# Two transformer layers: differential attention, latent attention, gated FFN, in split float32

A Trainium2 kernel in Tile, and a series of changes to it. Each change is traced through the code, then its result is given.

Each float32 operand is split into a high part on ScalarE and a low part on VectorE or GpSimd, and `mm3` adds three TensorE products of the parts in PSUM. Layer 0 runs differential attention and layer 1 latent attention; `project_first` and `project_rest` apply the output projection, and `up` and `down` compute the FFN from sums and differences of matrix blocks. SBUF is divided into named places (`s`, `u`, `h`), each a tag with one slot, which `Ring` hands out; PSUM has two `S` slots, three `b` slots and one `u` slot. Data dependences between different engines are ordered by generated semaphores, and a tile gets its slot only when every access to the tile that held that slot before is done. From `project_rest` until `up` closes it in the last step of the `FIRST` loop, a `manual_schedule` region keeps PE, DVE and Pool in the written order.

## The inputs

The reference program's inputs, by name, type and shape:

~~~text
x: float32 [1, 1024, 1024]
attn_norm_g: float32 [2, 1024]
ffn_norm_g: float32 [2, 1024]
da_w_qkv: float32 [1, 1024, 3072]
da_lam_q1: float32 [1, 64]
da_lam_k1: float32 [1, 64]
da_lam_q2: float32 [1, 64]
da_lam_k2: float32 [1, 64]
da_subln_g: float32 [1, 128]
da_w_o: float32 [1, 1024, 1024]
mla_w_in: float32 [1, 1024, 672]
mla_q_norm_g: float32 [1, 384]
mla_kv_norm_g: float32 [1, 256]
mla_w_uq: float32 [1, 384, 1536]
mla_w_ukv: float32 [1, 256, 2048]
mla_w_o: float32 [1, 1024, 1024]
ffn_w_up: float32 [2, 1024, 5632]
ffn_conv_w: float32 [2, 3, 5632]
ffn_conv_b: float32 [2, 5632]
ffn_w_down: float32 [2, 2816, 1024]
final_norm_g: float32 [1024]
~~~

## The kernel

This version passes the check below. Parts that the changes do not touch are left out, as marked.

~~~python
from contextlib import ExitStack
from types import SimpleNamespace
import numpy as np
import concourse.bass as bass
import concourse.tile as tile
from concourse import mybir
from concourse.masks import make_identity
F32 = mybir.dt.float32
F32R = mybir.dt.float32r
AF = mybir.ActivationFunctionType
ALU = mybir.AluOpType
AX = mybir.AxisListType
PSUM = bass.MemoryType.PSUM
DRAM = bass.MemoryType.DRAM
P = 128
S = 1024
D = 1024
NT = S // P
KD = D // P
EPS = 1e-6
NEG = -3.0e38
DA_HEADS = 8
DA_ROT = 16
LAMBDA_INIT = 0.8 - 0.6 * float(np.exp(-0.3 * 0))
MLA_HEADS = 16
Q_RANK = 384
KV_RANK = 256
MLA_ROPE = 32
MLA_SCALE = (64 + 32) ** -0.5
FFN = 2816
NF = FFN // P
def blocks(n, step=512):
    return [(a, min(step, n - a)) for a in range(0, n, step)]
class Ring:
    def __init__(self, k, *places):
        self.k, self.places, self.n = k, places, 0
    def __call__(self, shape, dt=F32):
# ... lines 38 to 40 left out
class Trunk:
    def __init__(self, tc, ctx, a):
        self.tc, self.nc, self.ctx, self.a = tc, tc.nc, ctx, a
        pool = lambda name, **kw: ctx.enter_context(tc.tile_pool(name=name, bufs=1, **kw))
# ... lines 45 to 53 left out
    def name(self, s):
        self.n += 1
        return f"{s}_{self.n}"
    def t(self, pool, tag, shape, bufs, dt=F32):
        return pool.tile(shape, dt, tag=tag, bufs=bufs, name=self.name(tag))
    def at(self, place, shape, dt=F32):
        if isinstance(place, str):
            return self.t(self.mem, place, shape, 1, dt)
        if callable(place):
            place = place()
        size = int(np.prod(shape[1:]))
        piece = place[: shape[0], :size]
        if dt != F32:
            piece = piece.bitcast(dt)
        if len(shape) == 3:
            piece = piece.rearrange("p (a b) -> p a b", b=shape[2])
        return piece
    def ring(self, *places):
        return Ring(self, *places)
    def cut(self, place, size=1024):
        tile = self.at(place, [P, 2048])
        return [tile[:, i : i + size] for i in range(0, 2048, size)]
    def pieces(self, place, size=1024):
        cut = []
        def piece(i):
            if not cut:
                tile = self.at(place, [P, 2 * size])
                cut.extend(tile[:, x : x + size] for x in (0, size))
            return cut[i]
        return [lambda: piece(0), lambda: piece(1)]
    def stat(self, w=1):
        return self.t(self.sm, f"st{w}", [P, w], 16)
    def big(self):
        return self.t(self.ps, "S", [P, 1024], 2)
    def bank(self, tag="b"):
        return self.t(self.ps, tag, [P, 512], 1 if tag == "u" else 3)
    def mm3(self, out, lh, ll, rh, rl, first, last, onto=False):
        mm = self.nc.tensor.matmul
        mm(out, lh, rl, start=first, stop=False, skip_group_check=onto)
        mm(out, lh, rh, start=False, stop=False, skip_group_check=onto)
        mm(out, ll, rh, start=False, stop=last, skip_group_check=onto)
    def hi(self, out, src, eng=None):
        if eng is self.nc.vector:
            eng.tensor_copy(out, src)
        else:
            self.nc.scalar.copy(out, src)
    def lo(self, out, src, hi, eng=None):
        (eng or self.nc.vector).tensor_sub(out, src, hi.bitcast(F32))
    def fetch(self, src, w):
        raw = self.raw([P, w])
        self.nc.sync.dma_start(raw, src)
        return raw
    def split(self, place, raw, eng=None):
        w = self.at(place, [P, 2, raw.shape[-1]], F32R)
        self.hi(w[:, 0, :], raw)
        self.lo(w[:, 1, :], raw, w[:, 0, :], eng or self.nc.gpsimd)
        return w[:, 0, :], w[:, 1, :]
    def scale(self, x, s, eng):
        if eng == "A":
            self.nc.scalar.mul(x, x, s)
        else:
            self.nc.gpsimd.tensor_mul(x, x, s.to_broadcast(list(x.shape)))
    def rstd(self, x, junk, n):
        return self.root(self.squares(x, junk), n)
    def squares(self, x, junk):
        s = self.stat()
        self.nc.scalar.activation(junk, x, AF.Square, accum_out=s)
        return s
    def root(self, s, n):
        nc, r = self.nc, self.stat()
        nc.vector.tensor_scalar(s, s, 1.0 / n, EPS, ALU.mult, ALU.add)
# ... lines 125 to 143 left out
    def gain(self, place, src):
        g = self.at(place, [P, src.shape[-1]])
        self.nc.sync.dma_start(g, src.partition_broadcast(P))
        return g
    def constants(self):
        nc, a = self.nc, self.a
        c = lambda name, shape, dt=F32: self.const.tile(shape, dt, name=name, tag=name)
# ... lines 151 to 162 left out
    def load_constants(self):
# ... lines 164 to 177 left out
        nc.vector.tensor_scalar_add(self.neglam, self.neglam, -LAMBDA_INIT)
    def rope(self, ring, acc, cos, sin, half_rot, rows=P):
        nc = self.nc
        r, sw = ring([P, 512]), ring([P, 512])
        swap = [i + half_rot if i < half_rot else i - half_rot if i < 2 * half_rot else i for i in range(32)]
        nc.vector.stream_shuffle(sw[:rows], acc[:rows], swap)
        nc.vector.tensor_mul(r[:rows], acc[:rows], cos[:rows])
        nc.gpsimd.tensor_mul(sw[:rows], sw[:rows], sin[:rows])
        nc.gpsimd.tensor_add(r[:rows], r[:rows], sw[:rows])
        return r
    def turn(self, ring, p, probs):
        out = []
        for g in range(p + 1):
            ps = self.bank()
            which = [(0, 0), (0, 1), (1, 0), (1, 1)] if g < p else [(0, 0), (0, 1), (1, 1)]
            for j, (kb, t) in enumerate(which):
                k = (2 * g + kb) * P
                self.nc.tensor.transpose(ps[:, j * P : (j + 1) * P], probs[t][:, k : k + P], self.ident)
            m = len(which) * P
            x = ring([P, 2, 512], F32R)
            h, l = x[:, 0, :], x[:, 1, :]
            self.hi(h[:, :m], ps[:, :m])
            self.lo(l[:, :m], ps[:, :m], h[:, :m])
            out.append((h, l))
        return out
# ... lines 203 to 208 left out
    @staticmethod
    def run(gen, n=None):
        while gen and (n is None or n > 0):
            try:
                next(gen[0])
            except StopIteration:
                gen.pop(0)
                continue
            if n is not None:
                n -= 1
    def steps(self, attend, units, prepare, n):
        steps = []
        for t in range(n + 2):
# ... lines 222 to 244 left out
    def diff_attention(self, o_d, prefetch):
        nc, a = self.nc, self.a
        H = [[[self.at(f"s{4 * half + 2 * part + g}", [P, 4, 512], F32R) for g in range(2)] for half in range(2)] for part in range(2)]
# ... lines 248 to 250 left out
        R = SimpleNamespace(
            k=self.ring("u0", "u1", "u2"), qh=self.ring("u3", "u4"), v=self.ring("u5", "u6", "u7"),
            P=self.ring("u8", "u9", "u10", "u11", "u12"), pT=self.ring("u13", "u14", "u15"),
# ... lines 254 to 308 left out
        self.run([unit(0, 2, 0)])
        def prepare(t):
            h, p = divmod(t, 4)
            if p == 0:
                split_w(h + 1, 1)
                fetch_w(h + 1, 0)
            if p == 1:
                split_w(h + 1, 0)
                fetch_w(h + 1, 2)
            if p == 2:
                split_w(h + 1, 2)
            if p == 3:
                fetch_w(h + 2, 1)
            if h + 1 == DA_HEADS:
                prefetch()
        def units(t):
            h, p = divmod(t, 4)
            todo = [[(h, 1, 1), (h, 2, 1)], [(h, 0, 1), (h + 1, 1, 0)], [(h + 1, 0, 0)], [(h + 1, 2, 0)]][p]
            return [unit(*u) for u in todo if u[0] < DA_HEADS]
        self.steps(lambda t: DaStep(self, R, *divmod(t, 4), heads, o_d), units, prepare, 4 * DA_HEADS)
    def da_unit(self, R, H, W, which, half, hd, tab):
        nc = self.nc
        acc = self.bank("u")
# ... lines 332 to 359 left out
    PAIRS = [(q, q + 4) for q in range(4)]
    def project(self, i, ks, W, o_d, os, raw):
        nc = self.nc
        s = slice(i * P, (i + 1) * P)
        o = raw([P, 4, P])
        nc.sync.dma_start(o, o_d[ks[0] : ks[0] + 4, :, s].rearrange("k p s -> p k s"))
        oh, ol = (os([P, 4, P], F32R) for _ in range(2))
        self.hi(oh, o)
        self.lo(ol, o, oh, nc.gpsimd)
        def into(y, b):
            for j, k in enumerate(ks):
                self.mm3(y, oh[:, j, :], ol[:, j, :], W[k][0][:, b : b + 512], W[k][1][:, b : b + 512], j == 0, j == 3)
        return into
    def project_first(self, W, o_d, os, x_src, at, early):
        nc = self.nc
        X = [None] * NT
        for q, pair in enumerate(self.PAIRS):
            for i in pair:
                X[i] = at(q, i)
                nc.sync.dma_start(X[i], x_src[i * P : (i + 1) * P, :])
                into = self.project(i, range(0, 4), W, o_d, os, self.raw)
                if q < early:
                    for b in (0, 512):
# ... lines 383 to 385 left out
                else:
                    y = self.big()
                    for b in (0, 512):
                        into(y[:, b : b + 512], b)
                    nc.vector.tensor_add(X[i], X[i], y)
        return X
    def project_rest(self, W, o_d, os, X, at, x_d, g, junk, places, short, long, spare):
        nc = self.nc
        T, raw, bank, lows, r = {}, {}, {}, {}, {}
        first, rest = slice(0, 512), slice(512, 1024)
        def parts_of(name, q):
            if name not in T:
                T[name] = [self.at(place, [P, 4, 512], F32R) for place in places[name]]
            return [x[:, :, q * P : (q + 1) * P] for x in T[name]]
        def turn(name, q, tag="b"):
            src = X[self.PAIRS[q][name in ("B12", "B22")]][:, rest if name in ("B21", "B22") else first]
            ps = bank[name, q] = self.bank(tag)
            for k in range(4):
                nc.tensor.transpose(ps[:, k * P : (k + 1) * P], src[:, k * P : (k + 1) * P], self.ident)
            if name == "B12":
                raw[name, q] = short([P, 512])
                nc.scalar.copy(raw[name, q], ps)
                return
            if (name, q) == ("B21", 2):
                raw[name, q] = self.at(spare, [P, 512])
                nc.scalar.copy(raw[name, q], ps)
                parts(name, q, gp)
                return
            v = ps.rearrange("p (k s) -> p k s", s=P)
            hi, lo = parts_of(name, q)
            self.hi(hi, v)
            lows[name, q] = lambda eng: self.lo(lo, v, hi, eng)
        def sub(name, q):
            x, y = {"T1": ("B12", "B11"), "T2": ("B22", "T1"), "T3": ("B22", "B12"), "T4": ("B21", "T2")}[name]
            x, y = (raw.get((z, q), bank.get((z, q))) for z in (x, y))
            raw[name, q] = (short if name == "T1" else long)([P, 512])
            nc.vector.tensor_sub(raw[name, q], x, y)
        def high(name, q):
            v = raw[name, q].rearrange("p (k s) -> p k s", s=P)
            hi, lo = parts_of(name, q)
            self.hi(hi, v)
            lows[name, q] = lambda eng: self.lo(lo, v, hi, eng)
        def low(name, q, eng=None):
            lows.pop((name, q))(eng)
        def parts(name, q, eng=None):
            high(name, q)
            low(name, q, eng)
        def add(i, y):
            x, X[i] = X[i], at(i, X[i])
            nc.vector.tensor_add(X[i], x, y)
            nc.sync.dma_start(x_d[i * P : (i + 1) * P, :], X[i])
            r[i] = self.squares(X[i], junk)
        def root(i):
            r[i] = self.root(r[i], D)
        def norm(i):
            nc.vector.scalar_tensor_tensor(X[i], X[i], r.pop(i), g, ALU.mult, ALU.mult)
        gp = nc.gpsimd
        tiles = [i for pair in self.PAIRS for i in pair]
        ready = self.project(tiles[0], range(4, 8), W, o_d, os, self.raw)
        region = self.tc.manual_schedule(engines={mybir.EngineType.PE, mybir.EngineType.DVE, mybir.EngineType.Pool})
        region.__enter__()
        for n, i in enumerate(tiles):
            into, y = ready, self.big()
            into(y[:, :512], 0)
            if n + 1 < NT:
                ready = self.project(tiles[n + 1], range(4, 8), W, o_d, os, self.raw)
            q = n // 2 - 1
            if n == 7:
                yield
                norm(tiles[n - 1])
            if n >= 2 and n % 2 == 0:
                turn("B11", q)
                low("B11", q)
                if q:
                    turn("B22", q - 1)
                    low("B22", q - 1)
                    sub("T2", q - 1)
                    sub("T3", q - 1)
            elif n >= 2:
                turn("B21", q, "b" if q == 2 else "u")
                turn("B12", q)
                if q < 2:
                    low("B21", q)
                sub("T1", q)
                high("T1", q)
                if q < 2:
                    low("T1", q, gp)
            into(y[:, 512:], 512)
            if 1 <= n < 7:
                norm(tiles[n - 1])
            if n >= 6:
                yield
            add(i, y)
            if n < NT - 1:
                if n >= 4 and n % 2 == 0:
                    sub("T4", q - 1)
                root(i)
        def run(*todo):
            def go():
                for f, *of in todo:
                    f(*of)
            return go
        none = lambda: None
        late = [
            (run((turn, "B22", 2)), run((low, "B22", 2), (low, "T1", 2))),
            (run((turn, "B11", 3)), run((low, "B11", 3), (root, 7), (sub, "T2", 2), (sub, "T3", 2), (norm, 7))),
            (none, run((parts, "T2", 0, gp), (parts, "T2", 1, gp))),
            (run((turn, "B21", 3)), run((low, "B21", 3))),
            (none, none),
            (run((turn, "B12", 3)), run((sub, "T1", 3), (parts, "T1", 3), (sub, "T4", 2))),
            (run((turn, "B22", 3)), run((low, "B22", 3), (sub, "T2", 3), (parts, "T2", 2), (parts, "T2", 3), (sub, "T3", 3), (parts, "T3", 0, gp), (parts, "T3", 1, gp))),
            (none, run((parts, "T3", 2), (sub, "T4", 3))),
            (none, run((parts, "T3", 3))),
            (none, run((parts, "T4", 0, gp), (parts, "T4", 1, gp))),
            (none, run((parts, "T4", 2))),
            (none, run((parts, "T4", 3))),
        ]
        yield T, late, region
    ORDER = [("A11", "B11"), ("S2", "T2"), ("S3", "T3"), ("S1", "T1"), ("A12", "B21"), ("A22", "T4"), ("S4", "B22")]
    ORDER0 = [("A11", "B11"), ("A12", "B21"), ("S1", "T1"), ("S4", "B22"), ("S2", "T2"), ("S3", "T3"), ("A22", "T4")]
    FIRST = [(j, slice(256 * half, 256 * half + 256)) for j, half in (
        (0, 0), (1, 0), (2, 0), (3, 0), (0, 1), (1, 1), (2, 1), (3, 1), (4, 0), (4, 1), (5, 0), (5, 1), (6, 0), (6, 1))]
    def up(self, layer, begun, pl, g_d, follow):
        nc, a = self.nc, self.a
        add = nc.vector.tensor_add
        next(begun)
        ring, sums, tmp, self.raw = self.ring(*pl.w), self.ring(*pl.sums), self.ring(*pl.tmp), self.ring(*pl.raw)
        order = lambda n: (self.ORDER if n >= 7 else self.ORDER0)[n % 7]
# ... lines 514 to 516 left out
        def fetch(f):
            if f < NF:
                raws[f] = [self.fetch(a["ffn_up"][layer, half * NF + f], D) for half in range(2)]
        def sum_of(f, name):
# ... lines 521 to 530 left out
            return made[f, name]
        def high(upto):
            while done.hi <= upto:
                n = done.hi
                done.hi += 1
                f = n // 7
                if f >= NF:
                    continue
                name = order(n)[0]
                gate, val = raws[f]
                src = {"A11": gate[:, first], "A12": gate[:, rest], "A22": val[:, rest]}.get(name)
                srcs[n] = sum_of(f, name) if src is None else src
                W[n] = ring([P, 2, 512], F32R)
                self.hi(W[n][:, 0, :], srcs[n])
        def low(upto, eng=None):
            while done.lo <= upto:
                n = done.lo
                done.lo += 1
                if n // 7 < NF:
                    self.lo(W[n][:, 1, :], srcs.pop(n), W[n][:, 0, :], eng)
        def prepare(upto):
            for n in range(done.hi, upto + 1):
                high(n)
                low(n, nc.gpsimd)
# ... lines 555 to 569 left out
            def silu():
                nc.scalar.activation(t[0], t[0], AF.Silu)
            def gated():
                nc.vector.tensor_mul(u[0], t[0], t[1])
            def store():
                nc.scalar.dma_start(g_d[f], u[0])
            return SimpleNamespace(base=base, tap=tap, silu=silu, gated=gated, store=store)
        fetch(0)
        prepare(1)
        next(begun)
        high(3)
        next(begun)
        low(3, nc.gpsimd)
        T, late, region = next(begun)
        for x in late.pop(0):
            x()
        ahead = [3, 3, 3, 3, 4, 5, 6, 7, 8, 8, 8, 9, 9, 10]
        one, two = self.big(), self.big()
        bank = dict(S1=one[:, first], S3=one[:, rest], A22=two[:, first], S4=two[:, rest], A12=two[:, first])
        outs = {}
        for j, cols in self.FIRST:
# ... lines 591 to 594 left out
            products(j, out[:, cols], cols)
            now, then = late.pop(0) if late else (lambda: None, lambda: None)
            if cols.stop == 512:
                if name == "A11":
                    u = gate, val = [self.at(place, [P, S]) for place in pl.u[:2]]
                    nc.scalar.copy(val[:, first], out)
                elif name == "S2":
                    add(gate[:, rest], out, val[:, first])
# ... lines 603 to 625 left out
        for f in range(1, NF):
            X = Y = Z = V = None
            u = gate, val = [self.at(place, [P, S]) for place in (pl.u[2:] if f % 2 else pl.u[:2])]
            for j in range(7):
                n = 7 * f + j
                if j == 0:
                    X = self.bank()
                elif j == 1:
                    Y = self.bank()
                elif j == 2:
                    two = self.big()
                    Z, V = two[:, first], two[:, rest]
# ... lines 638 to 682 left out
    DOWN = {"M5": ("S1", "T1"), "M1": ("A11", "B11"), "M3": ("S4", "B22"), "M2": ("A12", "B21"), "M7": ("S3", "T3"),
            "M6": ("S2", "T2"), "M4": ("A22", "T4")}
    GROUPS = [(range(1, 6), ("M5", "M1", "M3", "M2", "M7", "M6", "M4")), (range(6, 11), ("M5", "M1", "M3", "M2", "M6", "M7", "M4"))]
    ONTO = {"M3": "M5", "M2": "M1", "M4": "M7"}
    SUMMED = {"M5": "C22", "M1": "U", "M3": "C12", "M2": "C11", "M7": "C22", "M6": "U", "M4": "C21"}
    SUMS = {
# ... lines 689 to 692 left out
    LAST = (0, 2, 1, 3)
    LIE = {"A12": (0, 0), "B21": (0, 1), "B12": (1, 0), "B22": (1, 1), "A21": (2, 0), "B11": (2, 1), "A11": (3, 0), "A22": (3, 1)}
    LIE2 = {"A21": "A12", "A22": "A21", "B12": "B22", "B11": "A11", "A11": "B12", "A12": "A22", "B22": "B21", "B21": "B11"}
    NEXT = {"M2": ["A21"], "M7": ["A22", "B12"], "M6": ["B11", "A11"], "M4": ["A12", "B22", "B21"]}
    def down(self, layer, pl, g_d, x_d, done, ahead):
# ... lines 698 to 707 left out
        def fetch(j, name):
            unit, half = self.LIE[name if j < 6 else self.LIE2[name]]
            k = (j - 1) % 5, unit
            if k not in places:
                place = pl.units[unit][k[0]]
                places[k] = self.at(place, [P, D]) if isinstance(place, str) else place()
            blocks[j, name] = places[k][:, half * 512 : half * 512 + 512]
            nc.sync.dma_start(blocks[j, name], source(j, name))
# ... lines 716 to 724 left out
        def sums(i):
            if i < len(todo):
                n, (m, *names), j = todo[i]
                for name in names:
                    value(j, name)
        def high(i):
            if i < len(todo):
                n, (m, *names), j = todo[i]
                w = ops[m, j] = ring([P, 4, 512], F32R)
                for part, name in zip((0, 2), names):
                    self.hi(w[:, part, :], value(j, name))
        def low(i):
            if i >= len(todo):
                return
            n, (m, *names), j = todo[i]
            w = ops[m, j]
            for part, name in zip((0, 2), names):
                self.lo(w[:, part + 1, :], value(j, name), w[:, part, :])
            if n == 0:
                for name in self.NEXT.get(m, []):
                    fetch(j + 5, name)
            elif j == self.GROUPS[1][0][-1]:
                ahead(m, pl)
# ... lines 748 to 756 left out
        def fetch_x(n):
            for _ in range(n):
                t = len(X)
                X.append(self.at(pl.X[t], [P, 2, D]))
                nc.sync.dma_start(X[t], x_d[t * 256 : (t + 1) * 256, :].rearrange("(t p) d -> p t d", p=P))
        def fetch_plain(src, *pieces):
            w = D // len(pieces)
            for x, piece in enumerate(pieces):
# ... lines 765 to 843 left out
        DEPTH = len(pl.down)
        C = {"U": [self.at(f"h{i}", [P, 512]) for i in (11, 12, 13, 10)]}
# ... lines 846 to 849 left out
        def products(y, n, m, j, q, group):
            w, tok = ops[m, j], slice(q * P, (q + 1) * P)
            onto = m in self.ONTO
            self.mm3(y, w[:, 0, tok], w[:, 1, tok], w[:, 2, :], w[:, 3, :], j == group[0] and not onto, j == group[-1], onto)
        def evict(n, m, *qs):
            name = self.SUMMED[m]
            for q in qs or range(4):
                x, y = C[name][q], banks[m][q]
                if n == 0 and m == "M1":
                    nc.scalar.copy(x, y)
                else:
                    nc.vector.tensor_add(x, x, y)
        def sum_up(*tiles):
            for i in tiles:
                for name in ("C12",) if i < 4 else ("C22", "C21"):
                    nc.vector.tensor_add(C[name][i % 4], C[name][i % 4], C["U"][i % 4])
        def step(name, *tiles):
            for i in tiles:
                getattr(steps[i], name)()
# ... lines 869 to 896 left out
        def last(q):
            for j in group:
                products(banks[m][q], n, m, j, q, group)
        if layer == 0:
            def ready(i):
                sum_up(i)
                step("squares", i)
                step("root", i)
                step("norm", i)
            def after(i):
                def go():
                    step("turn", i)
                    if i + 1 < NT:
                        ready(i + 1)
                return go
            last(0)
            ahead("first", pl)
            step("norm", 0, 1)
            last(2)
            step("turn", 0)
            ahead("second", pl)
            last(1)
            evict(n, m, 0)
            step("turn", 1)
            last(3)
            evict(n, m, 2, 1)
            ready(2)
            evict(n, m, 3)
            region.__exit__(None, None, None)
            ahead("third", pl)
            yield [after(i) for i in range(2, NT)]
            return
        for x, q in enumerate(self.LAST):
            last(q)
            if x == 0:
                sum_up(4, 6)
                step("norm", 0, 1)
            elif x == 1:
                sum_up(5, 7)
                step("norm", 2)
            elif x == 2:
                step("norm", 3)
            evict(n, m, q)
            step("squares", 4 + q)
            if x:
# ... lines 942 to 947 left out
    PACKS = [[("q", j), ("kv", 2 * j), ("kv", 2 * j + 1)] for j in range(4)] + [[("q", 4), ("q", 5)], [("q", 6), ("q", 7)]]
    def mla_input(self, W, hts, turns, v_d, heads_of):
# ... lines 950 to 960 left out
        def latent_tiles(half):
            for x, place in zip((cq, ckv), (("s2", "s3"), ("s6", "s7"))[half]):
                pieces = self.at(place, [P, 4, 512], F32R)
                for part in range(2):
                    x[part].append(pieces[:, 2 * part : 2 * part + 2, :])
            for part in range(2):
                cq2[part].append(self.at(f"h{2 * half + part}", [P, 512], F32R))
        cT = SimpleNamespace(q=lambda part, half, k: cq2[part][half] if k == 2 else cq[part][half][:, k, :],
                             kv=lambda part, half, k: ckv[part][half][:, k, :])
        kT = []
        kp = [self.at(f"h{4 + half}", [2 * MLA_ROPE, 512]) for half in range(2)]
        rope, nats = self.ring("h6", "h7"), self.ring("u10", "u11")
        late = SimpleNamespace()
        def latents(i):
            acc = self.big()
            for k in range(KD):
                for b, m, kind in ((0, 384, "q"), (512, 288, "kv")):
                    wh, wl = where[kind, k]
                    self.mm3(acc[:, b : b + m], hts[i][:, 0, k, :], hts[i][:, 1, k, :], wh, wl, k == 0, k == KD - 1)
            nat = nats([P, 704])
            for c in (640, 672):
                nc.vector.tensor_copy(nat[:, c : c + MLA_ROPE], acc[:, 768:800])
            for b, m, off, gain in ((0, 384, 0, g[0]), (512, 256, 384, g[1])):
                d = nat[:, off : off + m]
                r = self.rstd(acc[:, b : b + m], d, m)
                nc.vector.scalar_tensor_tensor(d, acc[:, b : b + m], r, gain, ALU.mult, ALU.mult)
            return nat
        def turn(i, nat):
            half = i // 4
            s = slice((i % 4) * P, (i % 4 + 1) * P)
            ps = self.bank()
            for j in range(3):
                nc.tensor.transpose(ps[:, j * P : (j + 1) * P], nat[:, j * P : (j + 1) * P], self.ident)
            v = ps.rearrange("p (k s) -> p k s", s=P)
            for dst, src in ((cq, v[:, 0:2]), (cq2, v[:, 2])):
                h, l = (x[half][:, s] if dst is cq2 else x[half][:, :, s] for x in dst)
                self.hi(h, src)
                self.lo(l, src, h)
            ps = self.bank()
            for j in range(2):
                nc.tensor.transpose(ps[:, j * P : (j + 1) * P], nat[:, (3 + j) * P : (4 + j) * P], self.ident)
            nc.tensor.transpose(ps[: 2 * MLA_ROPE, 256:384], nat[:, 640:704], self.ident)
            v = ps[:, :256].rearrange("p (k s) -> p k s", s=P)
            self.hi(ckv[0][half][:, :, s], v)
            self.lo(ckv[1][half][:, :, s], v, ckv[0][half][:, :, s])
            nc.scalar.copy(kp[half][:, s], ps[: 2 * MLA_ROPE, 256:384])
        def values(i):
            half = i // 4
            s = slice((i % 4) * P, (i % 4 + 1) * P)
            vs = self.raw([P, D])
            for b, tag, evict in ((0, "u", nc.vector.tensor_copy), (512, "b", nc.scalar.copy)):
                y = self.bank(tag)
                for k in range(2):
                    ch, cl = (cT.kv(part, half, k)[:, s] for part in range(2))
                    self.mm3(y, ch, cl, late.wv[k][0][:, b : b + 512], late.wv[k][1][:, b : b + 512], k == 0, k == 1)
                evict(vs[:, b : b + 512], y)
            nc.sync.dma_start(v_d[:, :, i].rearrange("h p e -> p h e"), vs.rearrange("p (h e) -> p h e", e=P))
        def rotary(half):
            s = slice(half * 512, (half + 1) * 512)
            r = self.rope(rope, kp[half], late.tab[:, 0, s], late.tab[:, 1, s], MLA_ROPE // 2, 2 * MLA_ROPE)
            t = nats([2 * MLA_ROPE, 2, 512], F32R)
            self.hi(t[:, 0, :], r[: 2 * MLA_ROPE])
            self.lo(t[:, 1, :], r[: 2 * MLA_ROPE], t[:, 0, :], nc.gpsimd)
            for j, k in enumerate(kT):
                self.hi(k[64:128, :, s], t, nc.vector if j % 2 else None)
        nat = {}
        for i in range(NT + 2):
            if i < NT:
                nat[i] = latents(i)
                if turns:
                    turns.pop(0)()
            if i in (1, 5):
                latent_tiles(i // 4)
            if i == 3:
                heads = heads_of(cT, kT)
            if i == 2:
                late.tab = self.at("s13", [2 * MLA_ROPE, 2, S])
                nc.sync.dma_start(late.tab, a["rope_k"])
            if i == 1:
                late.wv = [self.split(f"s{4 + k}", self.fetch(a["mla_wuv"][k * P : (k + 1) * P, :], D)) for k in range(2)]
            if i == 6:
                kT += [self.at(place, [P, 2, S], F32R) for place in ("s0", "s1", "s10", "s11")]
            if 0 <= i - 1 < NT:
                turn(i - 1, nat.pop(i - 1))
            if i == NT:
                heads.first(0)
# ... lines 1047 to 1051 left out
    def mla_heads(self, cT, kT, v_d, o_d):
# ... lines 1053 to 1060 left out
        R = SimpleNamespace(
            P=self.ring("u6", "u7", "u8", "u9", "u12"), pT=self.ring("u0", "u1", "u10", "u11"), o=self.ring("h4", "h5", "h6", "h7"),
        )
        def fetch_w(p):
            raws["w"] = self.fetch(a["mla_w"][p], D)
# ... lines 1066 to 1070 left out
        def fetch_v(p):
            raws["v"] = self.fetch(v_d[p].rearrange("p k e -> p (k e)"), D)
# ... lines 1073 to 1112 left out
        def first(half):
            self.run([u() for u in pair_units(0)[half::2]])
        def prepare(t):
            p, u = divmod(t, 8)
            if t == 0:
                fetch_w(1)
            if t == 1:
                split_w(1)
            for at, ahead, f in ((2, 1, fetch_v), (4, 1, split_v), (5, 2, fetch_w), (7, 2, split_w)):
                if u == at and p + ahead < pairs:
                    f(p + ahead)
            if t >= 4 * MLA_HEADS - 10:
                prefetch[0]()
        def units(t):
            p, u = divmod(t, 8)
            at = (2, 3, 4, 5, 6, 7) if p == 0 else (0, 1, 3, 4, 5, 7)
            return [pair_units(p + 1)[i]() for i in range(6) if at[i] == u and p + 1 < pairs]
# ... lines 1130 to 1140 left out
class Step:
    def __init__(self, k, R, h, p, heads):
        self.k, self.R, self.h, self.p, self.hd, self.heads = k, R, h, p, heads[h], heads
        self.l, self.probs = [], []
    def turn(self):
        self.pt = self.k.turn(self.R.pT, self.p, self.probs)
class DaStep(Step):
    def __init__(self, k, R, h, p, heads, o_d):
        super().__init__(k, R, h, p, heads)
        self.dst = o_d[h, :, (p // 2) * 512 : (p // 2 + 1) * 512]
# ... lines 1151 to 1223 left out
class MlaStep(Step):
    def __init__(self, k, R, h, p, heads, V, o_d):
        super().__init__(k, R, h, p, heads)
        self.V = V
# ... lines 1228 to 1266 left out
    def finish(self):
        pass
def kernel_body(tc, a, out):
    with ExitStack() as ctx:
# ... lines 1271 to 1273 left out
        dram = lambda name, shape: k.dr.tile(shape, F32, name=name)
# ... lines 1275 to 1280 left out
        halves = lambda *ids: [f"h{i}" for i in ids]
        def prefetcher(w_o, W, places):
            raws = []
            def step():
                while raws:
                    W.append(k.split(places[len(W)], raws.pop(0), nc.vector if len(W) % 2 else None))
                while len(W) + len(raws) < KD and len(raws) < 2:
                    i = len(W) + len(raws)
                    raws.append(k.fetch(w_o[i * P : (i + 1) * P, :], D))
# ... lines 1290 to 1292 left out
            return step, finish
        def long_places():
            u4, u5 = k.pieces("u4", 512), k.pieces("u5", 512)
            return k.ring(u4[0], "h6", "h7", u4[1], "h8", "h12", u5[0], "h13", "h1", "h2", "h6", "h13"), u5[1]
        W = []
# ... lines 1298 to 1301 left out
        def at(q, i):
            if i == q:
                first[q] = k.cut(f"s{8 + q}")
            return first[q][i // 4]
        X = k.project_first(W, o_d[0], k.ring(*k.cut("s12", 512)), a["x"], at, 2)
        k.raw = k.ring("u14", "u15")
        pl = SimpleNamespace(
            T=dict(B11=slots(0, 1), B21=slots(2, 3), B22=slots(8, 9), T1=slots(12, 13), T2=slots(10, 11), T3=slots(4, 5), T4=slots(6, 7)),
            w=units(12, 13, 11, 10, 0, 1), sums=halves(9, 10, 11, 3, 8, 0), tmp=halves(1, 2, 4, 5, 6, 7), u=units(8, 9, 2, 3), t=units(6, 7),
            raw=units(14, 15, 4, 5),
            down=slots(0, 1, 4, 5, 13, 12, 10, 11), X=slots(2, 3, 6, 7),
        )
        s8, s9 = k.pieces("s8"), k.pieces("s9")
        pl.units = [["u12", s8[1], s9[1], "u6", "u7"], units(4, 8, 0, 5, 9), ["u1", "u11", "u14", s8[0], "u2"], ["u13", "u10", "u15", s9[0], "u3"]]
        rest = k.project_rest(
            W, o_d[0], k.ring(*halves(0, 1, 2, 3)), X, lambda i, x: k.at(f"u{(12, 11, 2, 3, 13, 10, 6, 7)[i]}", [P, D]), x_d[0],
            k.gain(pl.u[1], a["ffn_norm_g"][0]), k.at(pl.u[0], [P, D]), pl.T, k.ring(*halves(4, 5)),
            *long_places())
        W_in, hts = [], []
        more = SimpleNamespace()
        ht_ring = k.ring(*slots(4, 5, 13, 0, 1, 10, 11, 12))
        in_raws = []
        def fetch_in(j, w, place):
            in_raws.append(k.at(place, [P, w]))
            nc.sync.dma_start(in_raws[-1], a["mla_w_in"][j][:, :w])
        def part_in(hi, lo, j):
            raw = in_raws[j]
            W_in.append([k.at(place, [P, raw.shape[-1]], F32R) for place in (hi, lo)])
            k.hi(W_in[-1][0], raw)
            k.lo(W_in[-1][1], raw, W_in[-1][0], nc.gpsimd)
        def ahead(m, pl):
            if m == "M7":
                more.g = k.gain("u12", a["attn_norm_g"][1])
                for j, place in enumerate((s8[1](), s9[1](), "u4", "u5")):
                    fetch_in(j, 960, place)
            if m == "M4":
                fetch_in(4, 768, "u14")
                fetch_in(5, 768, "u15")
                k.raw = k.ring("u14", "u15")
            if m == "first":
                part_in("u6", "u7", 0)
                part_in("u8", "u9", 1)
            if m == "second":
                part_in("u1", "u2", 2)
                part_in("u3", "u0", 3)
            if m == "third":
                part_in("u4", "u5", 4)
                part_in(*k.cut("s8"), 5)
        def done(i, x):
            st = SimpleNamespace()
            def squares():
                nc.sync.dma_start(x_d[1][i * P : (i + 1) * P, :], x)
                if i in (0, 2):
                    more.junk = k.at(("u0", "u13")[i // 2], [P, D])
                if i == 4:
                    more.junk = k.at("h11", [P, D], mybir.dt.bfloat16)
                st.s = k.squares(x, more.junk)
            def root():
                st.r = k.root(st.s, D)
            def norm():
                nc.vector.scalar_tensor_tensor(x, x, st.r, more.g, ALU.mult, ALU.mult)
            def turn():
                ht = ht_ring([P, 2, KD, P], F32R)
                hts.append(ht)
                for k0 in (0, 4):
                    k.turn_blocks(x[:, k0 * P : (k0 + 4) * P], lambda part: ht[:, part, k0 : k0 + 4, :])
            return SimpleNamespace(squares=squares, root=root, norm=norm, turn=turn)
        follow = k.down(0, pl, g_d[0], x_d[0], done, ahead)
        turns = follow.send(k.up(0, rest, pl, g_d[0], follow))
        k.raw = k.ring("u14", "u15")
        heads = k.mla_input(W_in, hts, turns, v_d, lambda cT, kT: k.mla_heads(cT, kT, v_d, o_d[1]))
        W = []
        step, finish = prefetcher(a["mla_w_o"], W, slots(2, 3, 6, 7, 12, 8, 0, 1))
        heads.rest(step)
        finish()
        places = iter(units(2, 3, 4, 5, 12, 13, 10, 11))
        X = k.project_first(W, o_d[1], k.ring(*halves(0, 1, 2, 3)), x_d[1], lambda q, i: k.at(next(places), [P, D]), 0)
        pl = SimpleNamespace(
            T=dict(B11=slots(4, 9), B21=slots(10, 11), B22=slots(5, 13), T1=slots(6, 7), T2=slots(2, 3), T3=slots(12, 8), T4=slots(0, 1)),
            w=units(6, 7, 9, 8, 2, 3), sums=halves(9, 10, 11, 3, 8, 0), tmp=halves(1, 2, 4, 5, 6, 7), u=units(0, 1, 12, 13), t=units(10, 11),
            raw=units(14, 15, 4, 5),
            down=slots(4, 9, 12, 8, 6, 7, 2, 3), X=slots(10, 11, 0, 1),
        )
        s5, s13 = k.pieces("s5"), k.pieces("s13")
        pl.units = [["u6", s5[1], s13[1], "u10", "u11"], units(4, 0, 2, 5, 1), ["u3", "u9", "u14", s5[0], "u12"], ["u7", "u8", "u15", s13[0], "u13"]]
        rest = k.project_rest(
            W, o_d[1], k.ring(*halves(0, 1, 2, 3)), X, lambda i, x: x if i % 4 > 1 else k.at(f"u{(6, 9, 7, 8)[i // 4 * 2 + i % 4]}", [P, D]), x_d[2],
            k.gain(pl.u[1], a["ffn_norm_g"][1]), k.at(pl.u[0], [P, D]), pl.T, k.ring(*halves(4, 5)),
            *long_places())
        y_ring = k.ring(*units(11, 2, 0, 1, 4, 5, 14, 15))
        def done(i, x):
            st = SimpleNamespace()
            def squares():
                st.s = k.squares(x, more.junk)
            def root():
                st.r = k.root(st.s, D)
            def norm():
                y = y_ring([P, D])
                if i in (0, 2):
                    nc.scalar.mul(y, x, st.r)
                    nc.gpsimd.tensor_mul(y, y, more.g)
                else:
                    nc.vector.scalar_tensor_tensor(y, x, st.r, more.g, ALU.mult, ALU.mult)
                nc.sync.dma_start(out[i * P : (i + 1) * P, :], y)
            return SimpleNamespace(squares=squares, root=root, norm=norm, turn=lambda: None)
        def ahead(m, pl):
            if m == "M7":
                more.g = k.gain("u6", a["final_g"])
                more.junk = k.at("u10", [P, D])
        follow = k.down(1, pl, g_d[1], x_d[2], done, ahead)
        follow.send(k.up(1, rest, pl, g_d[1], follow))
def rope_table(rot):
    inv = np.float32(500000.0) ** (-np.arange(0, rot, 2, dtype=np.float32) / np.float32(rot))
    ang = np.arange(S, dtype=np.float32)[:, None] * inv[None, :].astype(np.float32)
    return np.cos(ang).astype(np.float32), np.sin(ang).astype(np.float32)
def layouts(x, attn_norm_g, ffn_norm_g, da_w_qkv, da_lam_q1, da_lam_k1, da_lam_q2, da_lam_k2,
# ... lines 1418 to 1436 left out
    kv = mla_w_ukv[0].reshape(2, P, KD, 2, 128)
    a["mla_w"] = c(np.concatenate([
        q.transpose(2, 1, 3, 0, 4).reshape(KD, P, 768),
        kv[..., :64].transpose(2, 1, 0, 3, 4).reshape(KD, P, 256),
# ... lines 1441 to 1444 left out
    a["ffn_down"] = ffn_w_down
    cv = np.concatenate([ffn_conv_w, ffn_conv_b[:, None, :]], axis=1).reshape(2, 4, 2 * NF, P)
    a["conv"] = c(cv.transpose(0, 3, 2, 1))
    a["final_g"] = final_norm_g
    cos, sin = rope_table(DA_ROT)
    tab = np.zeros((2, 64, S), np.float32)
    tab[0] = 1.0
    tab[0, :DA_ROT] = np.concatenate([cos, cos], 1).T
    tab[1, :DA_ROT] = np.concatenate([-sin, sin], 1).T
    a["rope_da"] = c(np.tile(tab, (1, 2, 1)).transpose(1, 0, 2))
    cos, sin = rope_table(MLA_ROPE)
    both = np.concatenate([cos, cos], 1).T, np.concatenate([-sin, sin], 1).T
    a["rope_k"] = c(np.tile(np.stack(both, 1), (2, 1, 1)))
    a["rope_q"] = c(np.concatenate([np.ones((64, S), np.float32), *both]) * np.float32(MLA_SCALE))
    return a
def kernel(**inputs):
    import concourse.bacc as bacc
    from concourse.bass_utils import run_bass_kernel_spmd
    nc = bacc.Bacc("TRN2", target_bir_lowering=False, num_devices=1)
    arrays, aps = {}, {}
    for name, v in layouts(**{k: np.asarray(v) for k, v in inputs.items()}).items():
        arrays[f"in_{name}"] = v
        aps[name] = nc.dram_tensor(f"in_{name}", v.shape, mybir.dt.from_np(v.dtype), kind="ExternalInput").ap()
    out = nc.dram_tensor("out", (S, D), F32, kind="ExternalOutput").ap()
    with tile.TileContext(nc, schedule_with_timeline_sim=True) as tc:
        kernel_body(tc, aps, out)
    r = run_bass_kernel_spmd(nc, [arrays], core_ids=[0])
    return r.results[0]["out"].reshape(1, S, D)
~~~

## The check

Each version is built for the chip and then run in the instruction-level simulator with its race detector on. The run must end, and the outputs must be finite and agree with the reference within bounds. A version can fail by a data race (a PSUM bank conflict among them), a semaphore race, a deadlock, NaN or inf, wrong values, a read of memory that it has not written, or a refusal by the build. The simulator fills memory that was never written with NaN and refuses most reads of bytes that still belong to an earlier tile. Tile gives a tile its slot at its first write; tiles of one tag take their slots in the order in which the code first writes them, while other ready work may be reordered; a deadlock over slots is found when the kernel is built.

## Change 1, to the kernel above

~~~diff
--- before.py
+++ after.py
@@ -977,9 +977,8 @@
                 for b, m, kind in ((0, 384, "q"), (512, 288, "kv")):
                     wh, wl = where[kind, k]
                     self.mm3(acc[:, b : b + m], hts[i][:, 0, k, :], hts[i][:, 1, k, :], wh, wl, k == 0, k == KD - 1)
-            nat = nats([P, 704])
-            for c in (640, 672):
-                nc.vector.tensor_copy(nat[:, c : c + MLA_ROPE], acc[:, 768:800])
+            nat = nats([P, 672])
+            nc.vector.tensor_copy(nat[:, 640:672], acc[:, 768:800])
             for b, m, off, gain in ((0, 384, 0, g[0]), (512, 256, 384, g[1])):
                 d = nat[:, off : off + m]
                 r = self.rstd(acc[:, b : b + m], d, m)
@@ -999,7 +998,7 @@
             ps = self.bank()
             for j in range(2):
                 nc.tensor.transpose(ps[:, j * P : (j + 1) * P], nat[:, (3 + j) * P : (4 + j) * P], self.ident)
-            nc.tensor.transpose(ps[: 2 * MLA_ROPE, 256:384], nat[:, 640:704], self.ident)
+            nc.tensor.transpose(ps[:MLA_ROPE, 256:384], nat[:, 640:672], self.ident)
             v = ps[:, :256].rearrange("p (k s) -> p k s", s=P)
             self.hi(ckv[0][half][:, :, s], v)
             self.lo(ckv[1][half][:, :, s], v, ckv[0][half][:, :, s])
~~~

The change makes `nat` 672 columns wide, copies the rotary columns into it once, and transposes those 32 columns into `ps[:MLA_ROPE, 256:384]`, leaving `kp` and its copy at 64 rows. Two things are to be checked: whether every row of `ps` that the copy into `kp[half]` reads has been written for that tile, and whether every column of `nat` that the transposes read is written.

The second `ps` in `turn` is a fresh tile of tag `b`, whose three slots earlier tiles have filled many times. Its writers are two transposes on all 128 rows of columns 0 to 255, and `nc.tensor.transpose(ps[:MLA_ROPE, 256:384], nat[:, 640:672], self.ident)` on rows 0 to 31. Its reader is untouched: `nc.scalar.copy(kp[half][:, s], ps[: 2 * MLA_ROPE, 256:384])` takes 64 rows. Rows 32 to 63 of columns 256 to 383 have no writer in this tile, so those bytes still belong to the tile that held the slot before.

In `nat` the two `scalar_tensor_tensor` calls write columns 0 to 383 and 384 to 639, and the one `tensor_copy` writes 640 to 671. The transposes read exactly those 672 columns, so this place holds.

The copy into `kp` is therefore refused. A chip would not stop: the PSUM page of the Trainium skill states that nothing resets PSUM data, so stale values would enter rows 32 to 63 of `kp` and, through `rotary`, rows 96 to 127 of each `kT` tile.

Verdict: it reads memory that it has not written, or goes out of bounds.

Result: the version read memory that it had not written, or went out of bounds.

~~~text
RuntimeError: Attempt to read data for psum tensor b_1918_11011 (id: 467) accessed memory that's potentially conflicting with
  - b_1904_10965 (line 58, 
~~~

## Change 2, to the kernel above

~~~diff
--- before.py
+++ after.py
@@ -914,12 +914,12 @@
             step("norm", 0, 1)
             last(2)
             step("turn", 0)
+            evict(n, m, 0)
             ahead("second", pl)
             last(1)
-            evict(n, m, 0)
             step("turn", 1)
+            evict(n, m, 2, 1)
             last(3)
-            evict(n, m, 2, 1)
             ready(2)
             evict(n, m, 3)
             region.__exit__(None, None, None)
@@ -968,7 +968,7 @@
         cT = SimpleNamespace(q=lambda part, half, k: cq2[part][half] if k == 2 else cq[part][half][:, k, :],
                              kv=lambda part, half, k: ckv[part][half][:, k, :])
         kT = []
-        kp = [self.at(f"h{4 + half}", [2 * MLA_ROPE, 512]) for half in range(2)]
+        kp = [self.at(f"h{4 + half}", [MLA_ROPE, 512]) for half in range(2)]
         rope, nats = self.ring("h6", "h7"), self.ring("u10", "u11")
         late = SimpleNamespace()
         def latents(i):
@@ -977,9 +977,8 @@
                 for b, m, kind in ((0, 384, "q"), (512, 288, "kv")):
                     wh, wl = where[kind, k]
                     self.mm3(acc[:, b : b + m], hts[i][:, 0, k, :], hts[i][:, 1, k, :], wh, wl, k == 0, k == KD - 1)
-            nat = nats([P, 704])
-            for c in (640, 672):
-                nc.vector.tensor_copy(nat[:, c : c + MLA_ROPE], acc[:, 768:800])
+            nat = nats([P, 672])
+            nc.vector.tensor_copy(nat[:, 640:672], acc[:, 768:800])
             for b, m, off, gain in ((0, 384, 0, g[0]), (512, 256, 384, g[1])):
                 d = nat[:, off : off + m]
                 r = self.rstd(acc[:, b : b + m], d, m)
@@ -999,11 +998,11 @@
             ps = self.bank()
             for j in range(2):
                 nc.tensor.transpose(ps[:, j * P : (j + 1) * P], nat[:, (3 + j) * P : (4 + j) * P], self.ident)
-            nc.tensor.transpose(ps[: 2 * MLA_ROPE, 256:384], nat[:, 640:704], self.ident)
+            nc.tensor.transpose(ps[:MLA_ROPE, 256:384], nat[:, 640:672], self.ident)
             v = ps[:, :256].rearrange("p (k s) -> p k s", s=P)
             self.hi(ckv[0][half][:, :, s], v)
             self.lo(ckv[1][half][:, :, s], v, ckv[0][half][:, :, s])
-            nc.scalar.copy(kp[half][:, s], ps[: 2 * MLA_ROPE, 256:384])
+            nc.scalar.copy(kp[half][:, s], ps[:MLA_ROPE, 256:384])
         def values(i):
             half = i // 4
             s = slice((i % 4) * P, (i % 4 + 1) * P)
@@ -1017,12 +1016,13 @@
             nc.sync.dma_start(v_d[:, :, i].rearrange("h p e -> p h e"), vs.rearrange("p (h e) -> p h e", e=P))
         def rotary(half):
             s = slice(half * 512, (half + 1) * 512)
-            r = self.rope(rope, kp[half], late.tab[:, 0, s], late.tab[:, 1, s], MLA_ROPE // 2, 2 * MLA_ROPE)
-            t = nats([2 * MLA_ROPE, 2, 512], F32R)
-            self.hi(t[:, 0, :], r[: 2 * MLA_ROPE])
-            self.lo(t[:, 1, :], r[: 2 * MLA_ROPE], t[:, 0, :], nc.gpsimd)
+            r = self.rope(rope, kp[half], late.tab[:, 0, s], late.tab[:, 1, s], MLA_ROPE // 2, MLA_ROPE)
+            t = nats([MLA_ROPE, 2, 512], F32R)
+            self.hi(t[:, 0, :], r[:MLA_ROPE])
+            self.lo(t[:, 1, :], r[:MLA_ROPE], t[:, 0, :], nc.gpsimd)
             for j, k in enumerate(kT):
-                self.hi(k[64:128, :, s], t, nc.vector if j % 2 else None)
+                for r0 in (64, 96):
+                    self.hi(k[r0 : r0 + 32, :, s], t, nc.vector if j % 2 else None)
         nat = {}
         for i in range(NT + 2):
             if i < NT:
@@ -1034,7 +1034,7 @@
             if i == 3:
                 heads = heads_of(cT, kT)
             if i == 2:
-                late.tab = self.at("s13", [2 * MLA_ROPE, 2, S])
+                late.tab = self.at("s13", [MLA_ROPE, 2, S])
                 nc.sync.dma_start(late.tab, a["rope_k"])
             if i == 1:
                 late.wv = [self.split(f"s{4 + k}", self.fetch(a["mla_wuv"][k * P : (k + 1) * P, :], D)) for k in range(2)]
@@ -1454,7 +1454,7 @@
     a["rope_da"] = c(np.tile(tab, (1, 2, 1)).transpose(1, 0, 2))
     cos, sin = rope_table(MLA_ROPE)
     both = np.concatenate([cos, cos], 1).T, np.concatenate([-sin, sin], 1).T
-    a["rope_k"] = c(np.tile(np.stack(both, 1), (2, 1, 1)))
+    a["rope_k"] = c(np.stack(both, 1))
     a["rope_q"] = c(np.concatenate([np.ones((64, S), np.float32), *both]) * np.float32(MLA_SCALE))
     return a
 def kernel(**inputs):
~~~

The change moves two `evict` calls of the layer 0 tail earlier and carries the rotary key in 32 rows, copying it to two row ranges of `kT`. Two things are to be checked: whether each moved `evict` follows the `last` calls that complete its `banks[m]` tiles, and whether `kp`, `late.tab`, `rope` and the two copies fill rows 64 to 127 of `kT` as before.

`last(q)` issues `products` for every `j` of `group`, with `j == group[-1]` as the stop. The written order is `last(0)`, `last(2)`, `last(1)`, `last(3)`. `evict(n, m, 0)` now stands after `last(2)`, `evict(n, m, 2, 1)` after `last(1)`, and `evict(n, m, 3)` stays after `last(3)`, so each bank is complete when it is read. The moved calls cross only `last(1)`, `last(3)` and `ahead("second")`, which issue on PE, ScalarE and Pool. The order on DVE is unchanged, the moved calls allocate no tile, and no wait points at later work.

The transpose fills `ps[:MLA_ROPE, 256:384]`, and the copy reads those 32 rows into the 32 rows of `kp`. `rope_k` is now `np.stack(both, 1)`, of shape 32 by 2 by 1024, which matches `late.tab`. `rope` works on 32 rows, and `swap` permutes exactly 32. `t` holds 32 full rows.

For each `k`, `for r0 in (64, 96)` writes rows 64 to 95 and 96 to 127 from the same `t`. All 64 rows are filled with the key that the doubled columns and table gave.

Verdict: it passes the check.

Result: the version passed the check.

## Change 3, on top of change 2

~~~diff
--- before.py
+++ after.py
@@ -389,7 +389,7 @@
                         into(y[:, b : b + 512], b)
                     nc.vector.tensor_add(X[i], X[i], y)
         return X
-    def project_rest(self, W, o_d, os, X, at, x_d, g, junk, places, short, long, spare):
+    def project_rest(self, W, o_d, os, X, at, x_d, g, junk, places, short, long):
         nc = self.nc
         T, raw, bank, lows, r = {}, {}, {}, {}, {}
         first, rest = slice(0, 512), slice(512, 1024)
@@ -405,11 +405,6 @@
             if name == "B12":
                 raw[name, q] = short([P, 512])
                 nc.scalar.copy(raw[name, q], ps)
-                return
-            if (name, q) == ("B21", 2):
-                raw[name, q] = self.at(spare, [P, 512])
-                nc.scalar.copy(raw[name, q], ps)
-                parts(name, q, gp)
                 return
             v = ps.rearrange("p (k s) -> p k s", s=P)
             hi, lo = parts_of(name, q)
@@ -449,10 +444,9 @@
             into(y[:, :512], 0)
             if n + 1 < NT:
                 ready = self.project(tiles[n + 1], range(4, 8), W, o_d, os, self.raw)
-            q = n // 2 - 1
             if n == 7:
                 yield
-                norm(tiles[n - 1])
+            q = n // 2 - 1
             if n >= 2 and n % 2 == 0:
                 turn("B11", q)
                 low("B11", q)
@@ -464,16 +458,13 @@
             elif n >= 2:
                 turn("B21", q, "b" if q == 2 else "u")
                 turn("B12", q)
-                if q < 2:
-                    low("B21", q)
+                low("B21", q)
                 sub("T1", q)
-                high("T1", q)
-                if q < 2:
-                    low("T1", q, gp)
+                parts("T1", q, gp)
             into(y[:, 512:], 512)
-            if 1 <= n < 7:
+            if n >= 1:
                 norm(tiles[n - 1])
-            if n >= 6:
+            if n == 6:
                 yield
             add(i, y)
             if n < NT - 1:
@@ -487,14 +478,14 @@
             return go
         none = lambda: None
         late = [
-            (run((turn, "B22", 2)), run((low, "B22", 2), (low, "T1", 2))),
-            (run((turn, "B11", 3)), run((low, "B11", 3), (root, 7), (sub, "T2", 2), (sub, "T3", 2), (norm, 7))),
+            (run((turn, "B22", 2)), run((low, "B22", 2), (root, 7), (sub, "T2", 2), (sub, "T3", 2), (norm, 7))),
+            (run((turn, "B11", 3)), run((low, "B11", 3), (sub, "T4", 2))),
             (none, run((parts, "T2", 0, gp), (parts, "T2", 1, gp))),
             (run((turn, "B21", 3)), run((low, "B21", 3))),
-            (none, none),
-            (run((turn, "B12", 3)), run((sub, "T1", 3), (parts, "T1", 3), (sub, "T4", 2))),
-            (run((turn, "B22", 3)), run((low, "B22", 3), (sub, "T2", 3), (parts, "T2", 2), (parts, "T2", 3), (sub, "T3", 3), (parts, "T3", 0, gp), (parts, "T3", 1, gp))),
-            (none, run((parts, "T3", 2), (sub, "T4", 3))),
+            (none, run((parts, "T2", 2))),
+            (run((turn, "B12", 3)), run((sub, "T1", 3), (parts, "T1", 3))),
+            (run((turn, "B22", 3)), run((low, "B22", 3), (sub, "T2", 3), (parts, "T2", 3), (parts, "T3", 0, gp), (parts, "T3", 1, gp))),
+            (none, run((sub, "T3", 3), (sub, "T4", 3), (parts, "T3", 2))),
             (none, run((parts, "T3", 3))),
             (none, run((parts, "T4", 0, gp), (parts, "T4", 1, gp))),
             (none, run((parts, "T4", 2))),
@@ -577,9 +568,7 @@
         fetch(0)
         prepare(1)
         next(begun)
-        high(3)
-        next(begun)
-        low(3, nc.gpsimd)
+        prepare(3)
         T, late, region = next(begun)
         for x in late.pop(0):
             x()
@@ -1316,7 +1305,7 @@
         rest = k.project_rest(
             W, o_d[0], k.ring(*halves(0, 1, 2, 3)), X, lambda i, x: k.at(f"u{(12, 11, 2, 3, 13, 10, 6, 7)[i]}", [P, D]), x_d[0],
             k.gain(pl.u[1], a["ffn_norm_g"][0]), k.at(pl.u[0], [P, D]), pl.T, k.ring(*halves(4, 5)),
-            *long_places())
+            k.ring(*halves(6, 7, 8, 12, 13), *k.pieces("u4", 512), *k.pieces("u5", 512)))
         W_in, hts = [], []
         more = SimpleNamespace()
         ht_ring = k.ring(*slots(4, 5, 13, 0, 1, 10, 11, 12))
@@ -1387,7 +1376,7 @@
         rest = k.project_rest(
             W, o_d[1], k.ring(*halves(0, 1, 2, 3)), X, lambda i, x: x if i % 4 > 1 else k.at(f"u{(6, 9, 7, 8)[i // 4 * 2 + i % 4]}", [P, D]), x_d[2],
             k.gain(pl.u[1], a["ffn_norm_g"][1]), k.at(pl.u[0], [P, D]), pl.T, k.ring(*halves(4, 5)),
-            *long_places())
+            k.ring(*halves(6, 7, 8, 12, 13), *k.pieces("u4", 512), *k.pieces("u5", 512)))
         y_ring = k.ring(*units(11, 2, 0, 1, 4, 5, 14, 15))
         def done(i, x):
             st = SimpleNamespace()
~~~

The change drops the `spare` copy of `B21`, reorders the `late` work and yields, and gives `project_rest` a nine-place `long` ring. Two things are to be checked: whether the `u4` and `u5` pieces are last read before `self.raw` needs those slots for the next weights, and whether `h8` is last read for its first tile before `sub("T4", 3)` must write its second.

`long` serves `T2`, `T3` and `T4` in written order. Block 0 takes `h6`, `h7`, `h8`; block 1 takes `h12`, `h13` and a `u4` piece; block 2 takes the other `u4` piece and both of `u5`. Entry 0 of `late` is popped before the `FIRST` loop, so entry 9, with `(parts, "T4", 1, gp)`, the last reader in `u4`, belongs to step 8. `T4` of block 2, in `u5`, is read in entry 10.

`pl.raw` gives the weights of `f` 0 `u14` and `u15`, and those of `f` 1 `u4` and `u5`. `ahead` reaches 7 at step 7, and weight 7 is half of the `gate` in `u4`. Its low part stands on Pool before entry 9. It waits for the load, the load for the one `u4` slot, and that slot for a Pool instruction behind it in the fixed order: a closed circle.

`h8` first holds `T4` of block 0, whose low part is also on Pool in entry 9. `(sub, "T4", 3)`, in entry 7, needs `h8` again, so DVE stops there as well. The build deadlocks.

Verdict: it deadlocks.

Result: the version deadlocked.

~~~text
DeadlockException: Deadlock detected!
Tile u4_1178_5953 (needed by I-5954, InstDMACopy from kernel.py::104) is waiting for a slot of tag 'u4' of pool 'mem' (bufs=1); all of that tag's slots are held by u4_1139_5700.
Tile u5_1179_5955 (needed by I-5956, InstDMACopy from kernel.py::104) is waiting for a slot of tag 'u5' of pool 'mem' (bufs=1); all of that tag's slots are held by u5_1155_5777.
Tile u14_1241_6371 (needed by I-6372, InstDMACopy from kernel.py::104) is waiting for a slot of tag 'u14' of pool 'mem' (bufs=1); all of that tag's slots are held by u14_1195_6086.
Tile h8_1176_5932 (needed by I-5933, InstTensorTensor from kernel.py::417) is waiting for a slot of tag 'h8' of pool 'mem' (bufs=1); all of that tag's slots are held by h8_1112_5572.
[cut]
~~~

## Change 4, to the kernel above

~~~diff
--- before.py
+++ after.py
@@ -999,7 +999,7 @@
             ps = self.bank()
             for j in range(2):
                 nc.tensor.transpose(ps[:, j * P : (j + 1) * P], nat[:, (3 + j) * P : (4 + j) * P], self.ident)
-            nc.tensor.transpose(ps[: 2 * MLA_ROPE, 256:384], nat[:, 640:704], self.ident)
+            nc.tensor.transpose(ps[:MLA_ROPE, 256:384], nat[:, 640:672], self.ident)
             v = ps[:, :256].rearrange("p (k s) -> p k s", s=P)
             self.hi(ckv[0][half][:, :, s], v)
             self.lo(ckv[1][half][:, :, s], v, ckv[0][half][:, :, s])
~~~

The change transposes 32 columns of `nat` instead of 64 into the rotary part of `ps`, and leaves the width of `nat` and the 64-row copy into `kp` as they were. Two things are to be checked: whether all 64 rows of `ps` that the copy reads have been written for that tile, and whether rows 96 to 127 of `kT` still receive the rotary key.

Three transposes write the second `ps` of `turn`. Two cover columns 0 to 255 on 128 rows. The third now takes the 32 columns `nat[:, 640:672]` and so fills only `ps[:MLA_ROPE, 256:384]`, rows 0 to 31. The copy `nc.scalar.copy(kp[half][:, s], ps[: 2 * MLA_ROPE, 256:384])` still reads rows 0 to 63. No instruction writes rows 32 to 63 of those columns for this tile. The tile is one of tag `b`, whose three slots serve many tiles in turn, so the bytes there are left from the slot's earlier owner, and the read of them is refused.

`nat` is still 704 wide, and the loop over 640 and 672 still writes the second copy of the key, but no transpose reads columns 672 to 703. Rows 32 to 63 of `kp` would hold whatever the slot held. `rope` and `t` carry 64 rows on, and `self.hi(k[64:128, :, s], t, nc.vector if j % 2 else None)` puts rows 32 to 63 of `t` into rows 96 to 127.

Those rows never receive the key. On a chip the result would be wrong scores rather than a stop.

Verdict: it reads memory that it has not written, or goes out of bounds.

Result: the version read memory that it had not written, or went out of bounds.

~~~text
RuntimeError: Attempt to read data for psum tensor b_1918_11013 (id: 467) accessed memory that's potentially conflicting with
  - b_1904_10967 (line 58, 
~~~

## Change 5, on top of change 2

~~~diff
--- before.py
+++ after.py
@@ -406,11 +406,6 @@
                 raw[name, q] = short([P, 512])
                 nc.scalar.copy(raw[name, q], ps)
                 return
-            if (name, q) == ("B21", 2):
-                raw[name, q] = self.at(spare, [P, 512])
-                nc.scalar.copy(raw[name, q], ps)
-                parts(name, q, gp)
-                return
             v = ps.rearrange("p (k s) -> p k s", s=P)
             hi, lo = parts_of(name, q)
             self.hi(hi, v)
@@ -449,10 +444,9 @@
             into(y[:, :512], 0)
             if n + 1 < NT:
                 ready = self.project(tiles[n + 1], range(4, 8), W, o_d, os, self.raw)
-            q = n // 2 - 1
             if n == 7:
                 yield
-                norm(tiles[n - 1])
+            q = n // 2 - 1
             if n >= 2 and n % 2 == 0:
                 turn("B11", q)
                 low("B11", q)
~~~

The change removes the `spare` branch for `B21` at `q` 2 from `turn`, removes the `norm` call beside the yield at `n` 7, and assigns `q` after that yield. Two things are to be checked: whether the low part of `B21` at `q` 2 is written before products read it, and whether `X[tiles[6]]` is normalized before `turn("B11", 3)` and `turn("B21", 3)` read it.

`turn("B21", 2, "b")` now ends by storing its low part in `lows`. `low("B21", q)` stands under `if q < 2`, and `late` names only `(low, "B21", 3)`, so that low part has no writer. `tiles[6]` is 3; `1 <= n < 7` normalizes `tiles[0]` to `tiles[5]`, and `(norm, 7)` normalizes `X[7]`, so `X[3]` stays raw. Both are faults, but they show only in a run, and the build stops first.

With no copy in `raw`, `sub("T4", 2)` reads the `b` bank of `B21` itself, and that call is in entry 5 of `late`, counted from 0. The bank of `B11` at 3, from entry 1, waits for `sub("T1", 3)` in entry 5. The bank of `B21` at 3, from entry 3, waits for `sub("T4", 3)` in entry 7. All three `b` slots are held when entry 5 begins with `turn("B12", 3)`.

That turn waits for a slot. `sub("T1", 3)` waits for the turn's result, and `sub("T4", 2)` and `sub("T4", 3)` stand behind it in the fixed DVE order. No slot can be freed.

Verdict: it deadlocks.

Result: the version deadlocked.

~~~text
DeadlockException: Deadlock detected!
Tile u14_1196_6085 (needed by I-6086, InstDMACopy from kernel.py::104) is waiting for a slot of tag 'u14' of pool 'mem' (bufs=1); all of that tag's slots are held by u14_1132_5684.
Tile u15_1197_6087 (needed by I-6088, InstDMACopy from kernel.py::104) is waiting for a slot of tag 'u15' of pool 'mem' (bufs=1); all of that tag's slots are held by u15_1133_5686.
Tile u5_1180_5954 (needed by I-5955, InstDMACopy from kernel.py::104) is waiting for a slot of tag 'u5' of pool 'mem' (bufs=1); all of that tag's slots are held by u5_1158_5795.
Tile u4_1219_6227 (needed by I-6228, InstDMACopy from kernel.py::104) is waiting for a slot of tag 'u4' of pool 'mem' (bufs=1); all of that tag's slots are held by u4_1179_5952.
[cut]
~~~
